# A change to a kernel

A Trainium2 kernel in raw Bass. Each change is traced through the code before it is run; then its result is given, and at the end why.

## The inputs

From the reference program:

~~~python
D_MODEL = 1024
BATCH = 1
SEQ = 256
DEPTH = 1
CHUNK = 64
EPS = 1e-6
GLA_HEADS = 4
GLA_DK = 64
GLA_DV = 128
GLA_GATE_RANK = 16
GLA_GATE_TAU = 16.0
GLA_GATE_BIAS_INIT = 2.0
ATT_HEADS = 8
ATT_DH = 64
N_BACK_CHUNKS = 8
BAND_CHUNKS = N_BACK_CHUNKS + 1
REL_CLIP = 256
MASK_VALUE = -1e30
N_EXPERTS = 32
TOP_K = 4
D_FF = D_MODEL
SWIGLU_ALPHA = 1.702
SWIGLU_LIMIT = 7.0
MOE_BLOCK = 256
GLA_QK_W = GLA_HEADS * GLA_DK
GLA_V_W = GLA_HEADS * GLA_DV
ATT_W = ATT_HEADS * ATT_DH
MIX_W = GLA_V_W + ATT_W
IN_SIZES = (GLA_QK_W, GLA_QK_W, GLA_V_W, GLA_GATE_RANK, GLA_V_W, ATT_W, ATT_W, ATT_W)
IN_W = sum(IN_SIZES)
IN_SPLITS = [int(s) for s in np.cumsum(IN_SIZES)[:-1]]
kernel_name = "hybrid_gla_bandattn_moe_block"
_drawn_inputs = setup_inputs
def setup_inputs(seed: int = 0) -> dict:
    key = jax.random.key(seed)
    ks = jax.random.split(key, 17)
    f32 = jnp.float32
    L, D = DEPTH, D_MODEL
    nrm = lambda k, shape, s: jax.random.normal(k, shape, f32) * s
    return {
        "x": nrm(ks[0], (BATCH, SEQ, D), 1.0),
        "norm1_g": 1.0 + nrm(ks[1], (L, D), 0.02),
        "w_in": nrm(ks[2], (L, D, IN_W), D ** -0.5),
        "gla_gate_up": nrm(ks[3], (L, GLA_GATE_RANK, GLA_QK_W), GLA_GATE_RANK ** -0.5),
        "gla_gate_bias": GLA_GATE_BIAS_INIT + nrm(ks[4], (L, GLA_QK_W), 0.1),
        "gla_norm_g": 1.0 + nrm(ks[5], (L, GLA_DV), 0.02),
        "q_norm_g": 1.0 + nrm(ks[6], (L, ATT_DH), 0.02),
        "k_norm_g": 1.0 + nrm(ks[7], (L, ATT_DH), 0.02),
        "rel_bias": nrm(ks[8], (L, ATT_HEADS, 2 * REL_CLIP + 1), 0.3),
        "w_out": nrm(ks[9], (L, MIX_W, D), MIX_W ** -0.5),
        "norm2_g": 1.0 + nrm(ks[10], (L, D), 0.02),
        "router_w": nrm(ks[11], (L, D, N_EXPERTS), D ** -0.5),
        "router_b": nrm(ks[12], (L, N_EXPERTS), 0.01),
        "moe_w_in": nrm(ks[13], (L, N_EXPERTS, D, 2 * D_FF), D ** -0.5),
        "moe_b_in": nrm(ks[14], (L, N_EXPERTS, 2 * D_FF), 0.01),
        "moe_w_out": nrm(ks[15], (L, N_EXPERTS, D_FF, D), D_FF ** -0.5),
        "moe_b_out": nrm(ks[16], (L, N_EXPERTS, D), 0.01),
    }
def setup_inputs(seed=0):
    import zlib
    import numpy as np
    out = dict(_drawn_inputs(seed))
    spreads = {}
    factors = {'q_norm_g': 3.012,
     'k_norm_g': 8.0,
     'moe_b_in': 8.0,
     'moe_b_out': 8.0,
     'gla_norm_g': 2.912,
     'router_b': 2.815}
    for name, (base, spread) in spreads.items():
        noise = np.random.default_rng([zlib.crc32(name.encode()), seed]).standard_normal(out[name].shape)
        drawn = base * np.exp(spread * noise) if base else spread * noise
        out[name] = __import__('jax').numpy.asarray(drawn.astype(out[name].dtype))
    for name, factor in factors.items():
        out[name] = (out[name] * factor).astype(out[name].dtype)
    return out
~~~

## The kernel

This version passes the check below. Parts that the changes do not touch are left out, as marked.

~~~python
import math
from contextlib import ExitStack
import concourse.bass as bass
from concourse import mybir
P = 128
D = 1024
S = 256
T = S // P
CHUNK = 64
NCH = S // CHUNK
KD = D // P
EPS = 1e-6
# ... lines 13 to 19 left out
GROUP = 512
# ... lines 21 to 27 left out
SLOTS = 64
ROUNDS = S // SLOTS
PAIRS = 2
EPI = 2 * PAIRS
ITERS = NE // EPI
SPARE_F = 2048
ROWS_IN, ROWS_OUT = 2, 4
CHUNK_F = ROWS_IN * 2 * F
RING = 8
IN_CHUNKS = 2 * KD // ROWS_IN
JOB_CHUNKS = IN_CHUNKS + 2 * KD // ROWS_OUT
ITER_CHUNKS = PAIRS * JOB_CHUNKS
EXTRA = 2
PIECES = {c: 2 for c in range(JOB_CHUNKS + IN_CHUNKS - 4, 2 * JOB_CHUNKS - 2)}
PIECES.update({2 * JOB_CHUNKS - 2: 4, 2 * JOB_CHUNKS - 1: 4})
FIRST_EXTRA = RING - EXTRA
F32 = mybir.dt.float32
F32R = mybir.dt.float32r
BF16 = mybir.dt.bfloat16
I32 = mybir.dt.int32
U32 = mybir.dt.uint32
ALU = mybir.AluOpType
ACT = mybir.ActivationFunctionType
AX = mybir.AxisListType.X
def build(nc, x, norm1_g, w_in, gla_gate_up, gla_gate_bias, gla_norm_g, q_norm_g, k_norm_g,
          rel_bias, w_out, norm2_g, router_w, router_b, moe_w_in, moe_b_in, moe_w_out,
          moe_b_out, out):
    with ExitStack() as ctx:
        def sb(name, shape, dt=F32):
            return ctx.enter_context(nc.sbuf_tensor(name, shape, dt))
# ... lines 58 to 64 stand in the diff
        ring = sb("ring", [P, RING, CHUNK_F])
        acc = sb("acc", [P, T, D])
        area = sb("area", [P, 15104])
        bias_parts = sb("bias_parts", [P, 3 * D], BF16)
        ident = sb("ident", [P, P])
        later = sb("later", [P, P])
        earlier = sb("earlier", [P, P], BF16)
        ones16 = sb("ones16", [P, P], BF16)
        four_idents = sb("four_idents", [P, NE])
        ones = sb("ones", [P, P])
        chunk_of = sb("chunk_of", [P, 2])
        eps = sb("eps", [P, 1])
        slot_iota = sb("slot_iota", [P, SLOTS])
        expert_iota = sb("expert_iota", [P, NE])
        expert_diff = sb("expert_diff", [P, P])
        pair_first = sb("pair_first", [P, NE // 2])
        gains = sb("gains", [P, 19 + KD])
        w_router = sb("w_router", [P, KD, NE])
        b_router = sb("b_router", [P, NE])
        stat = sb("stat", [P, 128])
        gates = sb("gates", [P, T, NE])
        mask = sb("mask", [P, T, NE], BF16)
        slot_of = sb("slot_of", [P, T, ROUNDS, NE])
        top_val = sb("top_val", [P, T, 8])
        top_idx = sb("top_idx", [P, T, 8], U32)
        top_idx_f = sb("top_idx_f", [P, T, 8])
        top_exp = sb("top_exp", [P, T, TOPK])
        counts = sb("counts", [1, 64])
        flags = sb("flags", [1, 32], I32)
        def part(base, off, *dims):
            n = 1
            for d in dims:
                n *= d
            v = base[:, off:off + n]
            if len(dims) == 1:
                return v
            names = "abc"[:len(dims)]
            return v.rearrange("p (%s) -> p %s" % (" ".join(names), " ".join(names)),
                               **{c: d for c, d in zip(names, dims)})
        def split_part(off, *dims):
            return part(parts, off, *dims)
        hT_high, hT_low = (split_part(i * KD * S, KD, S) for i in range(2))
        w_high = [split_part(2 * KD * S + i * 2 * GROUP, 2, GROUP) for i in range(SPLITS)]
        w_low = [split_part(2 * KD * S + (SPLITS + i) * 2 * GROUP, 2, GROUP) for i in range(SPLITS)]
        hT = part(area, 0, KD, S)
        mixT = hT
        proj = part(area, 2048, T, 6 * GROUP)
        proj_parts = mixes[:, 2048:2048 + T * 6 * GROUP]
        o = 8192
        gla_qT = part(area, o, 2, S)
        log_a = part(area, o + 512, T, S)
        decay_tok = part(area, o + 1024, T, S)
        k_dec = part(area, o + 1536, T, S)
        state = part(area, o + 2048, NCH, 2, S)
        x_squares = part(area, 2048, T, D)
        gla_o = part(area, o + 4096, T, GROUP)
        out_gate = part(area, o + 5120, T, GROUP)
        lrT = part(area, o + 6144, S)
        w_lr = part(area, o + 6400, KD, 32)
        gate_up = part(area, o + 4096, S)
        gate_bias = part(area, o + 4352, S)
        z = part(area, o + 4608, T, S)
        params = part(area, o + 6784, P)
        row_gains = area[32:36, o + 6656:o + 6912]
        spare = ring[:, :, :].rearrange("p s f -> p (s f)")
        A0 = 6 * SPARE_F
        scores = [part(spare, A0, AH, P), part(spare, A0 + 1024, AH, S)]
        probT = [part(spare, A0 + 3072, AH, S), part(spare, A0 + 5120, AH, P)]
        rel = [part(spare, A0 + 6144, AH, P), part(spare, A0 + 7168, AH, S)]
        att_qT = part(spare, A0 + 9216, AH // 2, S)
        att_kT = part(spare, A0 + 10240, AH // 2, S)
        square = part(spare, A0 + 11264, 2 * GROUP)
        bias_raw = part(spare, 5 * SPARE_F, D)
        bias_staged = [part(area, o + 5632, D // 2).bitcast(BF16), part(spare, 5 * SPARE_F + D, D // 2).bitcast(BF16),
                       part(area, o + 5120, D // 2).bitcast(BF16)]
        w_buf = [part(spare, (12 + 2 * (PLACE[g] % 2)) * SPARE_F, KD, GROUP) for g in range(6)]
        w_out_half = [part(spare, (14 - 2 * i) * SPARE_F, KD // 2, D) for i in range(2)]
        proj_cols = [(t * 6 + 2 * i) * GROUP for t in range(T) for i in range(3)]
        mix_high = [part(proj_parts, proj_cols[i], 2, GROUP) for i in range(3)]
        mix_low = [part(proj_parts, proj_cols[3 + i], 2, GROUP) for i in range(3)]
        mixT_high = part(mixes, 0, KD, S)
        mixT_low = part(mixes, o, KD, S)
        extra = [part(area, at, CHUNK_F) for at in (0, 9216)]
        sig = part(area, 1024, 2, GROUP)
        lin_c = part(area, 2048, 2, GROUP)
        act_t = part(area, 3072, 2, GROUP)
        x1 = part(area, 4096, 2, T, GROUP)
        x1T = part(area, 7168, KD, S)
        logits_T = part(area, 6656, S)
# ... lines 154 to 161 stand in the diff
        onehot = part(area, 14528, T * TOPK, NE)
        gated_hot = part(area, 14784, T * TOPK, NE)
        route_tmp = part(area, 15040, T, NE)
        bank = [ctx.enter_context(nc.psum_tensor(f"bank{i}", [P, 512], F32)) for i in range(8)]
        g1_in, g1_turned, g1_ready = map(sem, ("g1_in", "g1_turned", "g1_ready"))
        x_in0, params_in, small_in, rel_in, bias_in = map(sem, ("x_in0", "params_in", "small_in", "rel_in", "bias_in"))
        x_in = [x_in0, sem("x_in1")]
        out_stored = sem("out_stored")
        w_first_full = [sem(f"w_first_full{i}") for i in range(4)]
        w_in_full = [None] + [sem(f"w_in_full{g}") for g in range(1, 6)]
        w_out_full = [sem(f"w_out_full{b}") for b in range(2)]
        extra_full = [sem(f"extra_full{i}") for i in range(EXTRA)]
        ring_full = [sem(f"ring_full{s}") for s in range(RING)]
        piece_full = {c: [sem(f"piece_full{c}_{i}") for i in range(PIECES[c] - 1)] for c in PIECES}
        result_ready = sem("result_ready")
# ... lines 177 to 183 stand in the diff
        hT_psum, hT_written, hT_high_ready, hT_low_ready = map(
            sem, ("hT_psum", "hT_written", "hT_high_ready", "hT_low_ready"))
        w_high_ready, w_low_ready, units_used = map(sem, ("w_high_ready", "w_low_ready", "units_used"))
        proj_ready = sem("proj_ready")
        lr_psum, lr_ready, z_psum, z_ready, abs_z, log_ready = map(sem, ("lr_psum", "lr_ready", "z_psum", "z_ready", "abs_z", "log_ready"))
        qk_squared, qk_summed, qk_root, qk_normed = map(sem, ("qk_squared", "qk_summed", "qk_root", "qk_normed"))
        qkT_psum, qkT_ready = map(sem, ("qkT_psum", "qkT_ready"))
        score_psum, score_ready, max_ready, exp_ready, prob_ready = map(
            sem, ("score_psum", "score_ready", "max_ready", "exp_ready", "prob_ready"))
        glaq_psum, glaq_ready = map(sem, ("glaq_psum", "glaq_ready"))
        rev_psum, rev_exp, kdec_ready = map(sem, ("rev_psum", "rev_exp", "kdec_ready"))
        probT_psum, probT_ready, probT_dve = map(sem, ("probT_psum", "probT_ready", "probT_dve"))
        u_psum, state_ready = map(sem, ("u_psum", "state_ready"))
        att_psum, att_ready = map(sem, ("att_psum", "att_ready"))
        gate_sig, gla_psum, gla_squared, gla_summed, gla_root, gla_normed = map(
            sem, ("gate_sig", "gla_psum", "gla_squared", "gla_summed", "gla_root", "gla_normed"))
        glaT_psum, glaT_ready = map(sem, ("glaT_psum", "glaT_ready"))
        att_mixed, mix_psum, x1_ready = map(sem, ("att_mixed", "mix_psum", "x1_ready"))
        sq2, root2, rstd2 = map(sem, ("sq2", "root2", "rstd2"))
        mix_high_ready, mix_low_ready, mix_units_used = map(sem, ("mix_high_ready", "mix_low_ready", "mix_units_used"))
        att_low_ready, gla_low_ready, gate_applied = map(sem, ("att_low_ready", "gla_low_ready", "gate_applied"))
        sq2_bias, logitT_psum, logitT_ready = map(sem, ("sq2_bias", "logitT_psum", "logitT_ready"))
        x1T_psum, x1T_act, x1T_dve, logit_psum, top_ready, top_expd = map(
            sem, ("x1T_psum", "x1T_act", "x1T_dve", "logit_psum", "top_ready", "top_expd"))
        mask_ready, rank_psum, count_psum, slots_ready, flags_ready = map(
            sem, ("mask_ready", "rank_psum", "count_psum", "slots_ready", "flags_ready"))
        gated_ready, bias_pick_ready = map(sem, ("gated_ready", "bias_pick_ready"))
        chunks_used, route_ready, pack_psum, pack_ready, hidden_psum = map(
            sem, ("chunks_used", "route_ready", "pack_psum", "pack_ready", "hidden_psum"))
        lin_clipped, sig_ready, gate_ready, hidden_ready = map(
            sem, ("lin_clipped", "sig_ready", "gate_ready", "hidden_ready"))
# ... lines 215 to 220 stand in the diff
        def mix_weights(u):
            pair, dh = MIX_UNITS[u]
            return w_out_half[pair // 2][:, 2 * (pair % 2):2 * (pair % 2) + 2, dh * GROUP:(dh + 1) * GROUP]
        def static(it, n):
            return isinstance(it, int) and it == n
        def flag_column(quad, rnd):
            return (rnd - 1) * ITERS + quad
        def all_rounds(eng, run, last=None, more=None):
            run(0, 0, 0)
            with eng.Fori(1, ITERS - 1) as it:
                run(it, it, 0)
            run(ITERS - 1, ITERS - 1, 0)
            eng.wait_ge(flags_ready, 1)
            with eng.If(eng.value_load(flags[0:1, 24:25], min_val=0, max_val=1) != 0):
                if last:
                    last(True)
                done = eng.alloc_register("iterations_done")
                eng.reg_mov(done, ITERS)
                for rnd in range(1, ROUNDS):
                    with eng.Fori(0, ITERS) as quad:
                        col = eng.snap(quad + (rnd - 1) * ITERS)
                        flag = eng.value_load(flags[0:1, bass.ds(col, 1)], min_val=0, max_val=1)
                        with eng.If(flag != 0):
                            it = eng.snap(done, min_val=ITERS, max_val=ITERS * ROUNDS)
                            run(it, quad, rnd)
                            eng.reg_add(done, done, 1)
                        with eng.Else():
                            eng.nop()
                        eng.nop()
# ... lines 250 to 258 left out
        def _(sp):
# ... lines 260 to 265 left out
            def fill(buf, full, quad, c, piece=None):
                job, r = divmod(c, JOB_CHUNKS)
                if r < IN_CHUNKS:
                    k, e = divmod(r, 2)
                    rows = slice(k * ROWS_IN * P, (k + 1) * ROWS_IN * P)
                    src = moe_w_in[0, bass.ds(quad * EPI + 2 * job + e, 1), rows, :]
                    src = src.rearrange("a (p b) f -> p a (b f)", b=ROWS_IN)
                else:
                    k, e = divmod(r - IN_CHUNKS, 2)
                    rows = slice(k * ROWS_OUT * P, (k + 1) * ROWS_OUT * P)
                    src = moe_w_out[0, bass.ds(quad * EPI + 2 * job + e, 1), rows, :]
                    src = src.rearrange("a (p b) d -> p a (b d)", b=ROWS_OUT)
                if piece is not None:
                    width = CHUNK_F // PIECES[c]
                    cols = slice(piece * width, (piece + 1) * width)
# ... lines 281 to 355 left out
            def run(it, quad, rnd):
                first = static(it, 0)
                for c in range(RING if first else 0, ITER_CHUNKS):
                    if first and FIRST_EXTRA + RING <= c < 2 * RING:
                        continue
                    if static(it, ITERS - 1) and c in PIECES:
                        if c % 2 == 0:
                            sp.wait_ge(chunks_used, it * ITER_CHUNKS + c - RING + 2)
# ... lines 364 to 367 left out
                    sp.wait_ge(chunks_used, it * ITER_CHUNKS + c - RING + 1)
                    fill_ring(c % RING, quad, c)
            def store(n):
                dh, t = divmod(n, 2)
                cols = slice(dh * GROUP, (dh + 1) * GROUP)
# ... lines 373 to 384 left out
        def _(pool):
# ... lines 386 to 404 left out
            step(pool.affine_select(out=area[:, o:o + P], in_=ones[:, :], compare_op=ALU.is_gt, fill=0.0,
                                    base=0, pattern=[[1, P]], channel_multiplier=-1))
            step(pool.tensor_copy(earlier[:, :], area[:, o:o + P]))
# ... lines 408 to 425 left out
        def _(act):
            act.dma_start(params[0:8, :], norm1_g[0].rearrange("(k p) -> k p", p=P)).then_inc(g1_in, 16)
            units = [0]
            def high_parts(count):
                for n in range(units[0], units[0] + count):
                    at, i = divmod(n, UNITS)
# ... lines 432 to 435 left out
                    act.activation(w_high[n % SPLITS], w_buf[g][:, 2 * i:2 * i + 2, :], ACT.Copy)\
                        .then_inc(w_high_ready, 1)
                units[0] += count
            def hT_high_part(n):
                half, t = divmod(n, 2)
                act.wait_ge(hT_written, n + 1)
                act.activation(hT_high[:, 4 * half:4 * half + 4, t * P:(t + 1) * P],
                               hT[:, 4 * half:4 * half + 4, t * P:(t + 1) * P], ACT.Copy)\
# ... lines 444 to 448 left out
            def project_out(g):
                at = PLACE[g]
                act.wait_ge(units_used, UNITS * (at + 1))
                for t in range(T):
                    act.activation(proj[:, t, g * GROUP:(g + 1) * GROUP], bank[4 + 2 * (at % 2) + t][:, :],
                                   ACT.Copy, scale=stat[:, t:t + 1]).then_inc(proj_ready, 1)
# ... lines 455 to 465 left out
            def turned(n):
# ... lines 467 to 469 left out
                act.activation(dst[:, 2 * (n % 2):2 * (n % 2) + 2, :],
                               bank[(2, 3, 0, 1)[n]][:, :].rearrange("p (a b) -> p a b", a=2), ACT.Copy,
# ... lines 472 to 480 left out
            def probs_turned(n):
                act.wait_ge(probT_psum, n + 1)
                dst = probT[0][:, 4 * (n % 2):4 * (n % 2) + 4, P * (n // 2):P * (n // 2) + P]
                act.activation(dst, bank[4 + n % 2][:, :].rearrange("p (a b) -> p a b", a=4), ACT.Copy)\
                    .then_inc(probT_ready, 1)
            mix_units = [0]
            def mix_high_parts(count):
                for u in range(mix_units[0], mix_units[0] + count):
                    if u >= SPLITS:
                        act.wait_ge(mix_units_used, u - SPLITS + 1)
                    act.activation(mix_high[u % SPLITS], mix_weights(u), ACT.Copy).then_inc(mix_high_ready, 1)
                mix_units[0] += count
            def heads_mixed(n):
                act.wait_ge(att_psum, n + 1)
                act.activation(mixT_high[:, 4 + 2 * n:6 + 2 * n, :], bank[n][:, :].rearrange("p (a b) -> p a b", a=2),
                               ACT.Copy).then_inc(att_ready, 1)
# ... lines 497 to 513 left out
            act.activation(lrT, bank[0][:, 0:S], ACT.Copy).then_inc(lr_ready, 1)
# ... lines 515 to 524 left out
            act.activation(bias_staged[2][0:96, :], bias_raw[0:96, :], ACT.Copy).then_inc(bias_high, 1)
# ... lines 526 to 532 left out
            act.activation(bias_staged[1][0:96, :], bias_raw[0:96, :], ACT.Copy).then_inc(bias_mid, 1)
# ... lines 534 to 546 left out
            act.activation(gla_qT, bank[2][:, :].rearrange("p (a b) -> p a b", a=2), ACT.Copy,
# ... lines 548 to 593 left out
            for n in range(2):
                act.wait_ge(glaT_psum, n + 1)
                act.activation(mixT_high[:, 2 * n:2 * n + 2, :], bank[4 + n][:, :].rearrange("p (a b) -> p a b", a=2),
                               ACT.Copy, scale=gains[:, GN:GN + 1]).then_inc(glaT_ready, 1)
            mix_high_parts(2)
            def squares_of_x1(dh, t, into):
                act.wait_ge(x1_ready, 2 * dh + t + 1)
                act.activation(squares2[2 * dh + t], x1[:, dh, t, :], ACT.Square, accum_out=into).then_inc(sq2, 1)
            def x1_turned(n, t):
                act.wait_ge(x1T_psum, n)
                half = (n - 1) // 2
                act.activation(x1T[:, 4 * half:4 * half + 4, t * P:(t + 1) * P],
                               bank[2 + 2 * t + half][:, :].rearrange("p (a b) -> p a b", a=4), ACT.Copy).then_inc(x1T_act, 1)
            act.wait_ge(gla_low_ready, 2)
            for t in range(T):
                squares_of_x1(0, t, stat[:, 32 + t:33 + t])
            for t in range(T):
                x1_turned(t + 1, t)
            squares_of_x1(1, 0, stat[:, 34:35])
            x1_turned(3, 0)
            squares_of_x1(1, 1, stat[:, 35:36])
            act.wait_ge(sq2, 4)
            act.wait_ge(sq2_bias, 1)
            for t in range(T):
                act.activation(stat[:, 38 + t:39 + t], stat[:, 34 + t:35 + t], ACT.Sqrt, bias=stat[:, 36 + t:37 + t],
                               scale=1.0 / D).then_inc(root2, 1)
            act.wait_ge(top_ready, 1)
            for t in range(T):
                act.activation(top_exp[:, t, :], top_val[:, t, 0:TOPK], ACT.Exp, bias=stat[:, 4 + t:5 + t])\
                    .then_inc(top_expd, 1)
            def run(it, quad, rnd):
                for a in range(PAIRS):
                    j = it * PAIRS + a
                    for hf in range(2):
                        act.wait_ge(hidden_psum, 4 * j + 2 * hf + 1)
                        act.activation(sig[:, hf, :], bank[hf][:, :], ACT.Sigmoid, scale=ALPHA)\
                            .then_inc(sig_ready, 1)
                    for hf in range(2):
                        act.wait_ge(hiddenT_psum, 2 * j + hf + 1)
                        act.activation(actT[:, 4 * hf:4 * hf + 4, :],
                                       bank[4 + hf][:, :].rearrange("p (a b) -> p a b", a=4), ACT.Copy)\
# ... lines 635 to 644 stand in the diff
            steps = [0]
            def step(ins):
                steps[0] += 1
                ins.then_inc(vec_step, 1)
                dve.wait_ge(vec_step, steps[0])
            dve.wait_ge(g1_turned, 1)
            dve.tensor_copy(gains[:, 0:KD], bank[6][:, 0:KD]).then_inc(g1_ready, 1)
            dve.wait_ge(g1_ready, 1)
            units = [0]
            def low_parts(count):
                for n in range(units[0], units[0] + count):
                    at, i = divmod(n, UNITS)
                    g = ORDER[at]
                    dve.wait_ge(w_high_ready, n + 1)
                    dve.tensor_tensor(w_low[n % SPLITS], w_buf[g][:, 2 * i:2 * i + 2, :], w_high[n % SPLITS],
                                      ALU.subtract)\
                        .then_inc(w_low_ready, 1)
                units[0] += count
            def hT_quarter(n):
                half, t = divmod(n, 2)
                dve.wait_ge(hT_psum, n + 1)
                g = gains[:, G1 + 4 * half:G1 + 4 * half + 4].unsqueeze(2)
                dve.tensor_tensor(hT[:, 4 * half:4 * half + 4, t * P:(t + 1) * P],
                                  bank[2 * t + half][:, :].rearrange("p (c s) -> p c s", c=4),
                                  g.to_broadcast([P, 4, P]), ALU.mult).then_inc(hT_written, 1)
            def hT_low_part(n):
                half, t = divmod(n, 2)
                dve.wait_ge(hT_high_ready, n + 1)
                at = slice(4 * half, 4 * half + 4), slice(t * P, (t + 1) * P)
                dve.tensor_tensor(hT_low[:, at[0], at[1]], hT[:, at[0], at[1]], hT_high[:, at[0], at[1]],
                                  ALU.subtract).then_inc(hT_low_ready, 1)
# ... lines 676 to 716 left out
            def mix_low_parts(count):
                for u in range(mix_units[0], mix_units[0] + count):
                    dve.wait_ge(mix_high_ready, u + 1)
                    dve.tensor_tensor(mix_low[u % SPLITS], mix_weights(u), mix_high[u % SPLITS], ALU.subtract)\
# ... lines 721 to 738 left out
            dve.tensor_copy(gains[:, KD:G2ROW], bank[2][:, KD:G2ROW])
            dve.tensor_copy(gains[:, G2ROW:], bank[3][:, 0:KD]).then_inc(gains_ready, 1)
# ... lines 741 to 753 left out
            dve.tensor_tensor(bias_raw[0:96, :], bias_raw[0:96, :], bias_staged[2][0:96, :], ALU.subtract)\
# ... lines 755 to 761 left out
            dve.tensor_tensor(bias_staged[0][0:96, :], bias_raw[0:96, :], bias_staged[1][0:96, :], ALU.subtract)\
# ... lines 763 to 765 left out
            dve.tensor_tensor(w_router[:, :, :], w_router[:, :, :],
                              gains[:, G2:G2 + KD].unsqueeze(2).to_broadcast([P, KD, NE]), ALU.mult)\
# ... lines 768 to 771 left out
            dve.scalar_tensor_tensor(log_a, z, 0.0, decay_tok, ALU.min, ALU.subtract).then_inc(log_ready, 1)
# ... lines 773 to 791 left out
            for n in range(NCH):
                t, c = divmod(n, 2)
                ub = bank[2 * c + t]
                for pr in range(2):
                    for b in range(2):
                        rows, cols = slice(64 * b, 64 * b + 64), slice(P * b, P * b + P)
# ... lines 798 to 814 left out
            def heads_low(n):
                dve.wait_ge(att_ready, n + 1)
                dve.tensor_tensor(mixT_low[:, 4 + 2 * n:6 + 2 * n, :], bank[n][:, :].rearrange("p (a b) -> p a b", a=2),
                                  mixT_high[:, 4 + 2 * n:6 + 2 * n, :], ALU.subtract).then_inc(att_low_ready, 1)
# ... lines 819 to 832 left out
            for t in range(T):
                for h in range(GH):
                    cols = slice(h * GDV, (h + 1) * GDV)
# ... lines 836 to 840 left out
            for n in range(2):
                dve.wait_ge(glaT_ready, n + 1)
                dve.scalar_tensor_tensor(mixT_low[:, 2 * n:2 * n + 2, :],
                                         bank[4 + n][:, :].rearrange("p (a b) -> p a b", a=2), gains[:, GN:GN + 1],
                                         mixT_high[:, 2 * n:2 * n + 2, :], ALU.mult, ALU.subtract).then_inc(gla_low_ready, 1)
            mix_low_parts(3)
            def residual(dh, t):
                dve.wait_ge(mix_psum, 2 if dh == 0 else 3 + t)
                dve.tensor_tensor(x1[:, dh, t, :], bank[(6, 7, 0, 1)[2 * t + dh]][:, :],
                                  acc[:, t, dh * GROUP:(dh + 1) * GROUP], ALU.add).then_inc(x1_ready, 1)
# ... lines 851 to 919 left out
                                      AX, ALU.add)
                step(ins)
            def route(j, a, quad, rnd, gated):
                for e in range(2):
                    for t in range(T):
                        n = quad * EPI + 2 * a + e
                        at = slot_of[:, t, rnd, bass.ds(n, 1)]
                        if gated:
                            ins = dve.tensor_scalar(pick_gated[a][:, t, e * SLOTS:(e + 1) * SLOTS], slot_iota[:, :],
                                                    at, gates[:, t, bass.ds(n, 1)], ALU.is_equal, ALU.mult)
                        else:
                            ins = dve.tensor_scalar(pick[a][:, t, e * SLOTS:(e + 1) * SLOTS], slot_iota[:, :],
                                                    at, stat[:, t:t + 1], ALU.is_equal, ALU.mult)
                ins.then_inc(gated_ready if gated else route_ready, 1)
            def packed(j, a):
                for n in range(2):
                    dve.wait_ge(pack_psum, 2 * j + n + 1)
                    g = gains[:, G2ROW + 4 * n:G2ROW + 4 * n + 4].unsqueeze(2)
                    dve.tensor_tensor(xeT[a][:, 4 * n:4 * n + 4, :], bank[6 + n][:, :].rearrange("p (c s) -> p c s", c=4),
                                      g.to_broadcast([P, 4, P]), ALU.mult).then_inc(pack_ready, 1)
            def hidden(j):
                for hf in range(2):
                    dve.wait_ge(hidden_psum, 4 * j + 2 * hf + 2)
                    dve.tensor_scalar(lin_c[:, hf, :], bank[2 + hf][:, :], 1.0 - LIMIT, 1.0 + LIMIT, ALU.max, ALU.min)\
                        .then_inc(lin_clipped, 1)
                    dve.wait_ge(sig_ready, 2 * j + hf + 1)
                    dve.wait_ge(lin_clipped, 2 * j + hf + 1)
                    dve.scalar_tensor_tensor(sig[:, hf, :], sig[:, hf, :], SIG_LIMIT, lin_c[:, hf, :], ALU.min, ALU.mult)\
                        .then_inc(gate_ready, 1)
# ... lines 949 to 961 stand in the diff
            def run(it, quad, rnd):
# ... lines 963 to 969 stand in the diff
                if first:
                    later_slots()
                    packed(0, 0)
                    spread_gates()
                    find_rounds()
                route(j + 1, 1, quad, rnd, False)
                route(j, 0, quad, rnd, True)
                route(j + 1, 1, quad, rnd, True)
                if not first:
# ... lines 979 to 986 stand in the diff
                combine(PAIRS * ITERS - 1)
            def tell_result():
                dve.drain().then_inc(result_ready, 1)
            all_rounds(dve, run, last_sums, tell_result)
        @block.tensor
        def _(pe):
            def keep_warm(count):
                for n in range(count):
                    pe.matmul(bank[7][:, 0:P], ident[:, :], ident[:, :], start=True, stop=True)
            pe.wait_ge(ident_ready, 1)
            pe.wait_ge(g1_in, 16)
            pe.transpose(bank[6][:, 0:KD], params[0:KD, :], ident[0:KD, 0:KD]).then_inc(g1_turned, 1)
            keep_warm(3)
            for half in range(2):
                for t in range(T):
                    pe.wait_ge(x_in[t], 16)
                    for k in range(4 * half, 4 * half + 4):
                        ins = pe.transpose(bank[2 * t + half][:, (k % 4) * P:(k % 4 + 1) * P],
                                           acc[:, t, k * P:(k + 1) * P], ident[:, :])
                    ins.then_inc(hT_psum, 1)
            keep_warm(4)
            def project(g, between):
                at = PLACE[g]
                if at >= 2:
                    pe.wait_ge(proj_ready, 2 * (at - 1))
                for i in range(UNITS):
                    n = at * UNITS + i
                    pe.wait_ge(w_low_ready, n + 1)
                    high, low = w_high[n % SPLITS], w_low[n % SPLITS]
                    for t in range(T):
                        if at == 0:
                            pe.wait_ge(hT_low_ready, 2 * (i // 2) + t + 1)
                        for kk in range(2):
                            k = 2 * i + kk
                            for h, w in ((hT_high, high), (hT_high, low), (hT_low, high)):
                                ins = pe.matmul(bank[4 + 2 * (at % 2) + t][:, :], h[:, k, t * P:(t + 1) * P], w[:, kk, :],
                                                start=(k == 0 and w is high and h is hT_high),
                                                stop=(k == KD - 1 and h is hT_low))
# ... lines 1025 to 1027 left out
            def low_rank():
                pe.wait_ge(small_in, 16 * 8)
                pe.wait_ge(hT_written, 4)
                for k in range(KD):
# ... lines 1032 to 1035 left out
            def turn_params():
                pe.wait_ge(params_in, 16 * 7)
                pe.transpose(bank[2][:, 0:19], params[0:19, :], ident[0:19, 0:19])
                for b in range(ROWS_IN):
                    ins = pe.transpose(bank[3][:, b:KD:ROWS_IN], row_gains[:, b::ROWS_IN], ident[32:36, 32:36])
# ... lines 1041 to 1077 left out
            def score(t):
# ... lines 1079 to 1084 left out
                for half in range(1 if t == 0 else 2):
                    width = 4 if t == 0 else 2
                    for i in range(width):
                        pr = half * width + i
                        for b in range(2):
                            rows = slice(64 * b, 64 * b + 64)
# ... lines 1091 to 1095 left out
            def chunk_states():
# ... lines 1097 to 1099 left out
                for t in range(T):
                    for pr in range(2):
                        for c in range(2):
                            rows = slice(64 * c, 64 * c + 64)
# ... lines 1104 to 1126 left out
            pe.wait_ge(prob_ready, 2)
            pe.wait_ge(probT_ready, 2)
            turn_probs(1, 0, (4, 5))
            pe.wait_ge(state_ready, 4)
            turn_probs(1, 1, (0, 1))
            pe.wait_ge(glaq_ready, 1)
            for n in range(NCH):
                t, c = divmod(n, 2)
                for pr in range(2):
                    ins = pe.matmul(bank[2 + t][64 * c:64 * c + 64, pr * S:(pr + 1) * S],
                                    gla_qT[:, pr, n * CHUNK:(n + 1) * CHUNK], state[:, n, pr, :], start=True, stop=True)
                if c:
                    ins.then_inc(gla_psum, 1)
            pe.wait_ge(probT_ready, 4)
            pe.wait_ge(probT_dve, 2)
            for pr in range(4):
                for b in range(2):
                    h = 2 * pr + b
                    o_ = bank[pr // 2][64 * b:64 * b + 64, (pr % 2) * S:(pr % 2) * S + S]
                    vc = AV * GROUP + h * ADH
                    pe.matmul(o_, proj[:, 0, vc:vc + ADH], probT[0][:, h, :], start=True, stop=False)
                    ins = pe.matmul(o_[:, P:S], proj[:, 1, vc:vc + ADH], probT[1][:, h, :], start=False, stop=True)
                if pr % 2:
                    ins.then_inc(att_psum, 1)
            def hidden_bias(j, a, first):
                pe.wait_ge(bias_pick_ready, j + 1)
                if first:
                    pe.wait_ge(bias_placed, 16 * 9)
                    pe.wait_ge(x1_ready, 4)
# ... lines 1156 to 1162 stand in the diff
            def mix(count):
                for u in range(mix_units[0], mix_units[0] + count):
                    pair, dh = MIX_UNITS[u]
                    pe.wait_ge(mix_low_ready, u + 1)
                    if u < 4:
                        pe.wait_ge(att_low_ready, 1 if u == 0 else 2)
                    else:
                        pe.wait_ge(gla_low_ready, pair + 1)
                    high, low = mix_high[u % SPLITS], mix_low[u % SPLITS]
                    for t in range(T):
                        for kk in range(2):
                            k = 2 * pair + kk
                            for m, w in ((mixT_high, high), (mixT_high, low), (mixT_low, high)):
                                ins = pe.matmul(bank[(6, 7, 0, 1)[2 * t + dh]][:, :], m[:, k, t * P:(t + 1) * P], w[:, kk, :],
                                                start=(k == 4 and m is mixT_high and w is high),
                                                stop=(k == 3 and m is mixT_low))
                        if pair == 1 and t == 0:
                            ins.then_inc(mix_psum, 1)
                    ins.then_inc(mix_psum if pair == 1 else mix_units_used, 1)
                mix_units[0] += count
            def turn_x1(t, half):
                pe.wait_ge(x1_ready, 2 * half + t + 1)
                for k in range(4):
                    ins = pe.transpose(bank[2 + 2 * t + half][:, k * P:(k + 1) * P],
                                       x1[:, half, t, k * P:(k + 1) * P], ident[:, :])
                ins.then_inc(x1T_psum, 1)
            def logits(half):
                for i in range(4):
                    k = 4 * half + i
# ... lines 1192 to 1235 left out
            def pack(j, a, first):
# ... lines 1237 to 1239 left out
                for c in range(KD):
                    rows, b = divmod(c, ROWS_IN)
                    at = (rows % 2) * ROWS_IN * P + b
                    for t in range(T):
# ... lines 1244 to 1246 left out
                        if a == 1 and c == 0 and t == 0:
                            ins.then_inc(chunks_used, 1)
# ... lines 1249 to 1267 left out
            def up(it, j, a, first):
# ... lines 1269 to 1272 left out
                for k in range(KD):
                    if k % (KD // 2) == 0:
                        pe.wait_ge(pack_ready, 2 * j + 1 + 2 * k // KD)
                    rows, b = divmod(k, ROWS_IN)
                    c = a * JOB_CHUNKS + 2 * rows
                    for e in range(2):
                        row_arrived(it, c + e, b, ROWS_IN)
                    for n in (0, 2, 1, 3):
                        for e in range(2):
                            f = b * 2 * F + n * GROUP
                            ins = pe.matmul(bank[n][64 * e:64 * e + 64, :], xeT[a][:, k, 64 * e:64 * e + 64],
                                            chunk(c + e, first)[:, f:f + GROUP],
                                            start=False, stop=(k == KD - 1), skip_group_check=True)
                            if b == ROWS_IN - 1 and n == 3 and (e == 0 or k < KD - 1):
                                ins.then_inc(chunks_used, 1)
                        if k == KD - 1:
                            ins.then_inc(hidden_psum, 1)
            def turn(j, a, hf):
                pe.wait_ge(hidden_ready, 2 * j + hf + 1)
                for i in range(4):
                    ins = pe.transpose(bank[4 + hf][:, i * P:(i + 1) * P], act_t[:, hf, i::ROWS_OUT], ident[:, :])
                    if a == 1 and hf == 0 and i == 0:
                        ins.then_inc(chunks_used, 1)
# ... lines 1296 to 1301 left out
            def out_bias(j, a):
                pe.wait_ge(pack_ready, 2 * j + 4 if a == 0 else 2 * j + 2)
                if a:
                    pe.wait_ge(comb_added, 4 * j)
                for dh in range(2):
                    c0 = 2 * D + dh * GROUP
                    pe.matmul(bank[6 + dh][:, :], bias_pick[a], bias_parts[:, c0:c0 + GROUP],
                              start=True, stop=False, skip_group_check=True)
            def down(it, j, a, first):
                def slice_of(k, dh):
                    rows, b = divmod(k, ROWS_OUT)
                    c = a * JOB_CHUNKS + IN_CHUNKS + 2 * rows
                    for e in range(2):
                        f = b * D + dh * GROUP
                        ins = pe.matmul(bank[6 + dh][64 * e:64 * e + 64, :], actT[:, k, 64 * e:64 * e + 64],
                                        ring[:, (c + e) % RING, f:f + GROUP], start=False, stop=(k == KD - 1),
                                        skip_group_check=True)
                        if b == ROWS_OUT - 1 and dh == 1 and (e == 0 or k < KD - 1):
                            ins.then_inc(chunks_used, 1)
                    if k == KD - 1:
                        ins.then_inc(y_psum, 1)
                for k in range(KD):
                    rows, b = divmod(k, ROWS_OUT)
                    if b == 0:
                        pe.wait_ge(hiddenT_ready, 2 * j + 1 + rows)
                    if k == 2:
                        turn(j, a, 1)
                    for e in range(2):
                        row_arrived(it, a * JOB_CHUNKS + IN_CHUNKS + 2 * rows + e, b, ROWS_OUT)
                    for dh in range(2):
# ... lines 1332 to 1343 stand in the diff
                if not first:
                    pack(j, 0, False)
                up(it, j, 0, first)
                pack(j + 1, 1, False)
                if not first:
                    pe.wait_ge(comb_added, 4 * j)
                turn(j, 0, 0)
                turn_gates(j, 0)
                out_bias(j, 0)
                down(it, j, 0, first)
                spread(j)
                up(it, j + 1, 1, False)
                out_bias(j + 1, 1)
                turn(j + 1, 1, 0)
                turn_gates(j + 1, 1)
                down(it, j + 1, 1, False)
                spread(j + 1)
            all_rounds(pe, run)
_INS = ['x', 'norm1_g', 'w_in', 'gla_gate_up', 'gla_gate_bias', 'gla_norm_g', 'q_norm_g', 'k_norm_g',
        'rel_bias', 'w_out', 'norm2_g', 'router_w', 'router_b', 'moe_w_in', 'moe_b_in', 'moe_w_out', 'moe_b_out']
_OUTS = [((1, S, D), 'float32')]
def kernel(**inputs):
    import numpy as _np
    import concourse.bacc as _bacc
    from concourse import mybir as _mybir
    from concourse.bass_utils import run_bass_kernel_spmd as _run
    nc = _bacc.Bacc("TRN2", target_bir_lowering=False, num_devices=1)
    arrays, args = {}, []
    for name in _INS:
        a = _np.ascontiguousarray(inputs[name])
# ... lines 1374 to 1381 left out
~~~

## The check

Each version is built for the chip and then run in the instruction-level simulator with its race detector on. The run must end, and the outputs must be finite and agree with the reference within bounds. A version can fail by a data race, a semaphore race, a deadlock, NaN or inf, wrong values, a read of memory that it has not written, or a refusal by the build. The simulator fills memory that was never written with NaN and refuses most reads of bytes that still belong to an earlier tile.

## Change 1, to the kernel above

~~~diff
--- before.py
+++ after.py
@@ -58,7 +58,7 @@
         def sem(name):
             return ctx.enter_context(nc.semaphore(name))
         with nc.sbuf_tensor("below_area", [P, RING * CHUNK_F + T * D], F32):
-            with nc.sbuf_tensor("mix_parts", [P, 8192 + KD * S], F32R) as mix_parts:
+            with nc.sbuf_tensor("mix_parts", [P, 15104], F32R) as mix_parts:
                 mixes = mix_parts[:, :]
         with nc.sbuf_tensor("split_parts", [P, 5 * SPARE_F], F32R) as split_parts:
             parts = split_parts[:, :]
@@ -154,8 +154,8 @@
         xeT = [part(area, 7168 + 1024 * i, KD, P) for i in range(PAIRS)]
         squares2 = [part(area, 13376 + i * GROUP // 2, GROUP // 2).bitcast(BF16) for i in range(4)]
         actT = part(area, 9216, KD, P)
-        y_sb = part(area, 10240, 2, GROUP)
-        gatherT = part(area, 13376, S)
+        y_high, y_low = part(mixes, 10240, 2, GROUP), part(mixes, 11264, 2, GROUP)
+        gather_high, gather_low = part(mixes, 13376, S), part(mixes, 14144, S)
         pick = [part(area, 13632 + 256 * i, T, P) for i in range(PAIRS)]
         pick_gated = [part(area, 6144 + 256 * i, T, P) for i in range(PAIRS)]
         bias_pick = [part(area, 14400 + 64 * i, 64).bitcast(BF16) for i in range(PAIRS)]
@@ -177,7 +177,7 @@
         pool_step, ident_ready, consts_ready, pads_ready = map(sem, ("pool_step", "ident_ready", "consts_ready", "pads_ready"))
         bias_one, bias_high, bias_rest, bias_mid, bias_split, bias_placed = map(
             sem, ("bias_one", "bias_high", "bias_rest", "bias_mid", "bias_split", "bias_placed"))
-        vec_step, act_step = sem("vec_step"), sem("act_step")
+        vec_step = sem("vec_step")
         sq1, root1, rstd1 = map(sem, ("sq1", "root1", "rstd1"))
         router_scaled = sem("router_scaled")
         params_turned, gains_ready = map(sem, ("params_turned", "gains_ready"))
@@ -215,6 +215,7 @@
         hiddenT_psum, hiddenT_ready, gatherT_psum, gatherT_ready = map(
             sem, ("hiddenT_psum", "hiddenT_ready", "gatherT_psum", "gatherT_ready"))
         y_psum, y_ready, comb_psum, comb_added = map(sem, ("y_psum", "y_ready", "comb_psum", "comb_added"))
+        y_low_ready, gather_low_ready = map(sem, ("y_low_ready", "gather_low_ready"))
         G1, G2, GN, GQ, GK, G2ROW = 0, KD, 2 * KD, 2 * KD + 1, 2 * KD + 2, 2 * KD + 3
         block = ctx.enter_context(nc.Block())
         MIX_UNITS = ((2, 0), (2, 1), (3, 0), (3, 1), (0, 0), (1, 0), (0, 1), (1, 1))
@@ -635,10 +636,10 @@
                             .then_inc(hiddenT_ready, 1)
                         if hf == 0:
                             act.wait_ge(gatherT_psum, j + 1)
-                            act.activation(gatherT, bank[0][:, 0:S], ACT.Copy).then_inc(gatherT_ready, 1)
+                            act.activation(gather_high, bank[0][:, 0:S], ACT.Copy).then_inc(gatherT_ready, 1)
                     for dh in range(2):
                         act.wait_ge(y_psum, 2 * j + dh + 1)
-                        act.activation(y_sb[:, dh, :], bank[6 + dh][:, :], ACT.Copy).then_inc(y_ready, 1)
+                        act.activation(y_high[:, dh, :], bank[6 + dh][:, :], ACT.Copy).then_inc(y_ready, 1)
             all_rounds(act, run)
         @block.vector
         def _(dve):
@@ -949,13 +950,17 @@
                     dve.wait_ge(gate_ready, 2 * j + hf + 1)
                     dve.scalar_tensor_tensor(act_t[:, hf, :], bank[hf][:, :], LIMIT, sig[:, hf, :], ALU.min, ALU.mult)\
                         .then_inc(hidden_ready, 1)
+            def low_results(j):
+                dve.wait_ge(gatherT_ready, j + 1)
+                dve.tensor_tensor(gather_low, bank[0][:, 0:S], gather_high, ALU.subtract).then_inc(gather_low_ready, 1)
+                for dh in range(2):
+                    dve.wait_ge(y_ready, 2 * j + dh + 1)
+                    dve.tensor_tensor(y_low[:, dh, :], bank[6 + dh][:, :], y_high[:, dh, :], ALU.subtract)\
+                        .then_inc(y_low_ready, 1)
             def combine(j):
                 for n in range(4):
                     dh, t = divmod(n, 2)
-                    if n:
-                        dve.wait_ge(comb_psum, 3 * j + n)
-                    else:
-                        dve.wait_ge(chunks_used, JOB_CHUNKS * (j + 1))
+                    dve.wait_ge(comb_psum, 4 * j + n + 1)
                     v = acc[:, t, dh * GROUP:(dh + 1) * GROUP]
                     so_far = x1[:, dh, t, :] if static(j, 0) else v
                     dve.tensor_tensor(v, bank[4 + n][:, :], so_far, ALU.add).then_inc(comb_added, 1)
@@ -963,7 +968,7 @@
                 j = it * PAIRS
                 first = static(it, 0)
                 if not first:
-                    dve.wait_ge(comb_psum, 3 * j)
+                    dve.wait_ge(comb_psum, 4 * j)
                     pick_biases(0, quad)
                 route(j, 0, quad, rnd, False)
                 pick_biases(1, quad)
@@ -979,8 +984,10 @@
                     packed(j, 0)
                 hidden(j)
                 packed(j + 1, 1)
+                low_results(j)
                 combine(j)
                 hidden(j + 1)
+                low_results(j + 1)
                 if not static(it, ITERS - 1):
                     combine(j + 1)
             def last_sums(more_follows):
@@ -1156,7 +1163,7 @@
                     pe.wait_ge(x1T_act, 3)
                 else:
                     pe.wait_ge(hidden_ready, 2 * j)
-                    pe.wait_ge(gatherT_ready, j)
+                    pe.wait_ge(gather_low_ready, j)
                 for n in range(4):
                     pe.matmul(bank[n][:, :], bias_pick[a], bias_parts[:, n * GROUP:(n + 1) * GROUP],
                               start=True, stop=False, skip_group_check=True)
@@ -1332,12 +1339,21 @@
                         slice_of(k, dh)
             def spread(j):
                 pe.wait_ge(gatherT_ready, j + 1)
-                for n in range(4):
-                    dh, t = divmod(n, 2)
+                pe.wait_ge(gather_low_ready, j + 1)
+                for dh in range(2):
                     pe.wait_ge(y_ready, 2 * j + 1 + dh)
-                    ins = pe.matmul(bank[4 + n][:, :], gatherT[:, t * P:(t + 1) * P], y_sb[:, dh, :],
-                                    start=True, stop=True)
-                    ins.then_inc(comb_psum if n else chunks_used, 1)
+                    for t in range(T):
+                        tokens = slice(t * P, (t + 1) * P)
+                        ins = pe.matmul(bank[4 + 2 * dh + t][:, :], gather_high[:, tokens], y_high[:, dh, :],
+                                        start=True, stop=False)
+                        if dh == 0 and t == 0:
+                            ins.then_inc(chunks_used, 1)
+                        pe.matmul(bank[4 + 2 * dh + t][:, :], gather_low[:, tokens], y_high[:, dh, :],
+                                  start=False, stop=False)
+                    pe.wait_ge(y_low_ready, 2 * j + 1 + dh)
+                    for t in range(T):
+                        pe.matmul(bank[4 + 2 * dh + t][:, :], gather_high[:, t * P:(t + 1) * P], y_low[:, dh, :],
+                                  start=False, stop=True).then_inc(comb_psum, 1)
             def run(it, quad, rnd):
                 first = static(it, 0)
                 j = it * PAIRS
~~~

### Trace

1. The hunks in order:
   - `mix_parts` grows from 8192 + KD*S = 10240 to 15104 columns.
   - `y_sb` becomes `y_high` 10240..11264 and `y_low` 11264..12288 in `mixes`. `gatherT` becomes `gather_high` 13376..13632 and `gather_low` 14144..14400.
   - Semaphore `act_step` is dropped; `y_low_ready` and `gather_low_ready` are added.
   - ACT writes `gather_high` from bank 0 and `y_high[:, dh, :]` from bank 6+dh.
   - DVE gains `low_results(j)`, which reads bank 0, bank 6 and bank 7. `combine` now waits for `comb_psum` 4j+n+1.
   - DVE `run` waits for `comb_psum` 4j and calls `low_results(j)` before `combine(j)`, and `low_results(j + 1)` after `hidden(j + 1)`.
   - `hidden_bias` waits for `gather_low_ready`.
   - `spread` issues three products per bank over banks 4..7, with new waits.

2. Does the wider `mix_parts` still alias only `area`? `below_area` spans RING*CHUNK_F + T*D columns, exactly `ring` plus `acc`, so `mixes` starts where `area` starts. `area` is 15104 wide and `mixes` is now 15104 wide. They coincide. The highest new access ends at 14400.

3. Overlaps inside `area`. `actT` ends at 10240 and `y_high` begins there. `y_low` ends at 12288, below 13376. The two `pick` tiles cover 13632..14144, `gather_low` takes 14144..14400, and `bias_pick[0]` begins at 14400. `squares2[3]` is also 14144..14400, but its ACT writes precede `sq2`, which comes before the norm and routing that feed any expert work. `extra[1]` covers 9216..13312 (CHUNK_F 4096) and holds an input chunk of job 0. `y_low` is written after `y_ready`, hence after `down(0)`, which PE issues after `up(0)`. No clash is visible.

4. Operand legality. `gather_high`, `gather_low`, `y_high` and `y_low` are all F32R views, so each matmul has two operands of one dtype, as with `mixT_high` and `mix_high`. The DVE subtraction has one PSUM input and one SBUF input; the Trainium skill's PSUM page allows at most one tensor from PSUM. `gather_low` is a [128,256] result from bank 0 columns 0:S. Shapes agree.

5. Counts of `comb_psum`. The third group of matmuls in `spread` increments once per (dh, t): values 4j+1 to 4j+4 in the order (0,0), (0,1), (1,0), (1,1). `combine` uses dh, t = divmod(n, 2) and bank 4+n, the same order. For j = 0 the waits are 1, 2, 3, 4; for j = 1, 5 to 8. The run-head wait 4j for j = 2 is 8, reached after two spreads. `chunks_used` keeps one increment from `spread`, at dh 0, t 0, so its total per job is unchanged.

6. Can the order deadlock? For j = 0, DVE runs `hidden(0)`, `packed(1, 1)`, `low_results(0)`, `combine(0)`. PE runs `up`, `pack(1, 1)`, `turn`, `turn_gates`, `out_bias`, `down(0)`, `spread(0)`. The `y_ready` waits of DVE need `down(0)`, which needs hidden and packed work that DVE has already issued. `spread(0)` needs the low results that come before `combine(0)`. `hidden(1)` needs `up(1)`, after `spread(0)`. `out_bias(1, 1)` waits for `comb_added` 4, supplied by `combine(0)`. No cycle appears. The last iteration leaves the final combine to `last_sums`, after `low_results(j + 1)`, which also agrees.

7. Reuse of the SBUF results. ACT overwrites `y_high` for job 1 after `y_psum` 3, which comes from PE after all of `spread(0)`. The PSUM page states that matmuls start and complete in program order, so those reads have finished. `y_low` for job 1 waits for `y_ready` 3, behind the same chain. `gather_high` is overwritten after `gatherT_psum` 2, also after `spread(0)`; DVE's own read of it was finished by `gather_low_ready` 1, awaited in `spread(0)`. `gather_low` follows likewise.

8. Bank 0. DVE reads bank 0 for `gather_low`. The next PE write there, the bias of the following job, has `pe.wait_ge(gather_low_ready, j)`; for job 1 that is 1, set by `low_results(0)`. ACT's read precedes it through `gatherT_ready`. This closes.

9. Banks 6 and 7 are read twice now, by ACT for `y_high` and by DVE for `y_low`. Who may overwrite them? `spread` writes bank `4 + 2 * dh + t`. At dh = 0 that is banks 4 and 5, whose transposes ACT has already evacuated before `down` could finish. At dh = 1 it is bank 6 (t = 0) and bank 7 (t = 1).

10. Is bank 6 free at dh = 1? The dh = 0 pass ended with `pe.wait_ge(y_low_ready, 2 * j + 1 + dh)`, for j = 0 the value 1. That increment comes from the DVE subtraction reading bank 6. Bank 6 is safe.

11. Is bank 7 free? For j = 0, dh = 1, PE waits only for `y_ready` 2, ACT's copy of bank 7. It then issues t = 0 into bank 6 and t = 1 into bank 7 with `start=True`. DVE meanwhile has `dve.wait_ge(y_ready, 2 * j + dh + 1)`, also 2, then reads `bank[6 + dh]` = bank 7 against `y_high[:, 1, :]`. Its increment takes `y_low_ready` to 2, and PE waits for 2 only after both dh = 1 high products have been issued. Both sides are released by the same `y_ready` 2, and nothing orders the DVE read before the PE write. `gather_low_ready` is older and `comb_added` is later, so neither helps.

12. The effect: DVE may read y or the new product from bank 7, and both engines touch one bank and its quadrants together. The PSUM page calls this a collision. It recurs for every job; the last wait on `y_low_ready` arrives too late each time. The two matmuls into bank 6 ahead of it delay the write but supply no ordering.

13. Weighing: the layout, counts and order of engines hold. The missing order on bank 7 is present on every schedule from job 0 and is met by the race detector before any output comparison. The forecast is a data race between PE's `start=True` product into bank 7 and the DVE subtraction for `y_low[:, 1, :]`.

Verdict before the run: it fails with a data race (chance of passing: 4 in 100).

### Result

The version failed with a data race.

~~~text
PsumBankConflict: PSUM bank conflict (core 0): PE WRITE(bank7) and the earlier DVE READ(bank7) both use PSUM bank 7, partitions 0-31, and nothing orders them: the earlier instruction is DVE instruction #177 and engine PE is only synchronized with DVE instructions through #176.
Prior Instruction I-2145 : DVE TensorTensor wait:S[y_ready]>=2 out=[dt.float32r@mix_parts_set+11776:[[15104, 128], [1, 512]]] in=[dt.float32@bank7_set:[[512, 128], [1, 512]], dt.float32r@mix_parts_set+10752:[[15104, 128], [1, 512]]] op=AluOpType.subtract  update:S[y_low_ready]++1
Current Instruction I-4118 :  PE Matmult out=[dt.float32@bank7_set:[[512, 128], [1, 512]]] in=[dt.float32r@mix_parts_set+10752:[[15104, 128], [1, 512]], dt.float32r@mix_parts_set+13504:[[15104, 128], [1, 128]]] start_tensor_calc=True stop_tensor_calc=False tile_size=(128, 128) tile_position=(0, 0) 
~~~

## Trying a fix

Step 11 found it: DVE #177 is the `y_low[:, 1, :]` subtraction (`y_ready` >= 2, bank 7), and PE I-4118 is the `start=True` product at dh = 1, t = 1. PE knows DVE only through #176, so it needs the second `y_low_ready` increment before that product.

~~~diff
--- before.py
+++ after.py
@@ -1343,4 +1343,6 @@
                 for dh in range(2):
                     pe.wait_ge(y_ready, 2 * j + 1 + dh)
+                    if dh:
+                        pe.wait_ge(y_low_ready, 2 * j + 1 + dh)
                     for t in range(T):
                         tokens = slice(t * P, (t + 1) * P)
~~~

At dh = 1 PE now waits for `y_low_ready` 2j + 2 before any product enters bank 6 or 7, so both DVE reads precede the overwrites. `low_results(j)` needs only the gather and `y_ready`, neither of which needs `spread(j)` to finish, so no cycle forms. No count or tile changes. The remaining risk is a left-out wait around `pack` or `turn_gates`, or a second fault that the conflict hid; both look small. Chance of passing: 90 in 100.

The patched version passed the check.

The passing run confirms that the wait closes the reported conflict, with no second fault in the simulator; the patched version was not run on a chip. The patch cures the fault. It gives up the overlap of the dh = 1 products into bank 6 with the DVE read of bank 7, and leaves the later `pe.wait_ge(y_low_ready, 2 * j + 1 + dh)` redundant at dh = 1. Moving that wait above the high products would order bank 7 too.

## Why change 1 failed

The deciding rule, that unordered PE and DVE use of one bank is a conflict, comes from the message. The Trainium skill's PSUM page agrees: overlap on one bank and quadrant raises `PSUM_COLLISION` and corrupts reads. Before the change ACT was the only reader of y in bank 7, so `y_ready` 2 was enough. On a chip the results could be wrong if the two overlap; if PE wrote first, DVE would subtract from the wrong data.

The trace in hindsight. The forecast was right. Step 11 decided it, and step 10 correctly cleared bank 6 through the wait for 1. Step 8 assumes where `hidden_bias` is called, and step 7 where `turn_gates` issues its transposes; both rest on left-out lines. The patched version passed with the 15104-wide `mix_parts` and the `comb_psum` counts unchanged, which settles the layout, count and deadlock doubts of steps 2 to 8 for the simulator only.

To carry over. When a change gives a PSUM bank a second reader on another engine, check for every index that the next TensorE write to that bank in the same quadrants is ordered after the new reader's read, by its semaphore or by a chain of waits that follows it, and not only after the first reader's.
